# A change to a kernel

A Trainium2 kernel in raw Bass. Each change is traced through the code before it is run; then its result is given, and at the end why.

## The inputs

From the reference program:

~~~python
D_MODEL = 1024
BATCH = 1
SEQ = 256
DEPTH = 1
DEC_BATCH = 8
DEC_SEQ = 1
PAST_LEN = 256
PAGE_SIZE = 128
HEAD_DIM = 64
N_HEADS = D_MODEL // HEAD_DIM
ATTN_WIDTH = N_HEADS * HEAD_DIM
ROT_DIM = HEAD_DIM // 4
ROPE_THETA = 500000.0
MOBA_BLOCK = 256
MOBA_TOPK = 3
Q_CHUNK = 64
SSM_HEAD_DIM = 64
SSM_WIDTH = D_MODEL
SSM_HEADS = SSM_WIDTH // SSM_HEAD_DIM
SSM_GROUPS = 2
D_STATE = 128
CONV_W = 4
SSD_CHUNK = 128
CONV_DIM = SSM_WIDTH + 2 * SSM_GROUPS * D_STATE
MIX_WIDTH = ATTN_WIDTH + SSM_WIDTH
IN_COLS = 3 * ATTN_WIDTH + SSM_WIDTH + CONV_DIM + SSM_HEADS
PEER_HEADS = 8
PEER_NKEYS = 128
PEER_EXPERTS = PEER_NKEYS * PEER_NKEYS
PEER_QDIM = 256
PEER_TOPK = 16
PEER_CHUNK = 256
EPS = 1e-6
NEG_INF = -1e30
kernel_name = 'hybrid_moba_ssd_peer_step'
~~~

The reference program's inputs, by name, type and shape:

~~~text
x_prompt: float32 [1, 256, 1024]
x_sample: float32 [8, 1, 1024]
cache_k: float32 [1, 20, 128, 16, 64]
cache_v: float32 [1, 20, 128, 16, 64]
page_table: int32 [8, 2]
state_conv: float32 [1, 8, 3, 1536]
state_ssm: float32 [1, 8, 16, 64, 128]
g_mix: float32 [1, 1024]
w_in: float32 [1, 1024, 5648]
conv_w: float32 [1, 4, 1536]
conv_b: float32 [1, 1536]
dt_bias: float32 [1, 16]
a_log: float32 [1, 16]
d_skip: float32 [1, 16]
g_attn: float32 [1, 1024]
g_ssd: float32 [1, 1024]
w_out: float32 [1, 2048, 1024]
g_ffn: float32 [1, 1024]
peer_wq: float32 [1, 1024, 2048]
peer_keys: float32 [1, 8, 2, 128, 128]
peer_u: float32 [1, 16384, 1024]
peer_v: float32 [1, 16384, 1024]
g_final: float32 [1024]
~~~

## The kernel

This version passes the check below. Parts that the changes do not touch are left out, as marked.

~~~python
import math
from contextlib import ExitStack
import numpy as np
import concourse.bass as bass
from concourse import mybir
ALU = mybir.AluOpType
ACT = mybir.ActivationFunctionType
F32 = mybir.dt.float32
F32R = mybir.dt.float32r
BF16 = mybir.dt.bfloat16
U32 = mybir.dt.uint32
I32 = mybir.dt.int32
AX_X = mybir.AxisListType.X
P = 128
D = 1024
KD = D // P
TP = 256
NB = 8
NT = TP + NB
TT = TP // P
TILES = TT + 1
HD = 64
NH = 16
PAST = 256
PAGE = 128
NPG = PAST // PAGE
ROT = HD // 4
GROUPS = 2
CONV_W = 4
CONV_CH = 12
# ... lines 31 to 33 left out
PROJ = 4 * KD + CONV_CH
MIXC = 2 * KD
PH = 8
NKEY = 128
TOPK = 16
RING = 4
HS, NS = 4, 6
N_IN, N_OUT, N_Q = PROJ, KD * MIXC // KD, 2 * PH
EPS = 1e-6
SCALE = HD ** -0.5
NEG = -1e30
GRP = 4
NG = NKEY // GRP
PIECE = 4 * P
RAW = 8
# ... lines 49 to 55 stand in the diff
C_SWAP = C_LAST
C_HM = C_CM + P
C_SB = C_HM + NH
C_ALL = C_SB + NB
(P_GMIX, P_CW, P_CB, P_DSK, P_GAT, P_GSSD, P_GFFN, P_GFIN, P_DTB, P_ALOG) = np.cumsum(
    [0, KD, CONV_CH * CONV_W, CONV_CH, KD, KD, KD, KD, KD, 1]).tolist()
P_ALL = P_ALOG + 1
def constants():
# ... lines 64 to 66 left out
    half = ROT // 2
# ... lines 68 to 90 left out
def build(nc, t):
    ctx = ExitStack()
    with ctx:
        def sb(name, shape, dt=F32, where=ctx):
            return where.enter_context(nc.sbuf_tensor(name, shape, dt))
        def ps(name, where, shape=(P, 512)):
            return where.enter_context(nc.psum_tensor(name, list(shape), F32))
        stage_sems = []
        def sem(name):
            stage_sems.append(nc.alloc_semaphore(name=name))
            return stage_sems[-1]
# ... lines 102 to 108 left out
        par = sb("par", [P, P_ALL])
        ring = sb("ring", [P, RING, KD, P])
        res = sb("res", [P, KD, NT])
        rffn = sb("rffn", [P, NT])
        ig = sb("ig", [P, 3, NT])
        ident = cst[:, C_ID:C_ID + P]
        ones = cst[:, C_ONE:C_ONE + P]
# ... lines 116 to 120 left out
            def link(*ins):
                for x in ins:
                    x.then_inc(s, 1)
                n[0] += len(ins)
                eng.wait_ge(s, n[0])
# ... lines 126 to 128 left out
            def link(*ins):
                for x in ins:
                    x.then_inc(s, 1)
                n[0] += len(ins)
                eng.wait_ge(s, base + n[0])
            return link
        def opened(eng, *sems):
            for s in sems:
                eng.sem_inc(s, 1)
# ... lines 138 to 166 left out
        row = sb("row", [NH, 2, TP], where=st)
# ... lines 168 to 176 left out
        def part(flat, at, *shape):
            n = math.prod(shape)
            names = "abcde"[:len(shape)]
            flat = flat[:, at:at + n]
            if len(shape) == 1:
                return flat
            return flat.rearrange(f"p ({' '.join(names)}) -> p {' '.join(names)}", **dict(zip(names[1:], shape[1:])))
# ... lines 184 to 189 left out
        spot = 2 * GROUPS * NB * P
# ... lines 191 to 218 left out
        outs = [0]
        def store(eng, dst, src, n=1):
            outs[0] += n
            return eng.dma_start(dst, src).then_inc(out_done, 16)
# ... lines 223 to 235 left out
        rows, x_turned, bcd, x_copied, xw_ready, d_ready, eb_ready, e_ready, w_ready, hb_ready, h0_copied, h1_done, y_ready, y_done = map(
            sem, ("rows", "x_turned", "bcd", "x_copied", "xw_ready", "d_ready", "eb_ready", "e_ready", "w_ready", "hb_ready",
                  "h0_copied", "h1_done", "y_ready", "y_done"))
# ... lines 239 to 252 left out
        CT = [CONV_CH - 4 + n for n in range(4)] + list(range(KD))
        N_PAGES = 2 * NB * NPG
        with nc.Block() as block:
            @block.sync
            def _(sp):
# ... lines 258 to 272 left out
                def page(n):
# ... lines 274 to 276 left out
                    at = sp.value_load(ptab[0:1, b * NPG + g:b * NPG + g + 1], min_val=0, max_val=t["n_pool"] - 1)
# ... lines 278 to 592 left out
            def _(act):
# ... lines 594 to 603 left out
                def copy(i):
                    at = CT[i] if i < CONV_CH else (Q0, K0, V0, Z0)[(i - CONV_CH) % 4] + (i - CONV_CH) // 4
                    act.wait_ge(ring_used[i % RING], i // RING + 2)
                    nc.scalar.copy(proj[:, at, :], pj[i % 2][:, 0:NT]).then_inc(pj_copied, 1)
# ... lines 608 to 690 left out
                def sample_exps(b):
                    act.wait_ge(max6, b + 1)
                    nc.scalar.activation(p6[:, b], (swb, yb)[b % 2][0:NH, 0:PAST], ACT.Exp, bias=s6[:, 2, b:b + 1], scale=SCALE,
                                         accum_out=s6[:, 3, b:b + 1])
# ... lines 695 to 722 left out
            def _(dve):
# ... lines 724 to 729 left out
                def link(*ins):
                    for x in ins:
                        n = mark(x)
                    dve.wait_ge(own, n)
# ... lines 734 to 792 left out
                for k in range(TT):
                    last = acs[:, (k + 1) * P - 1:(k + 1) * P]
# ... lines 795 to 810 left out
                for k in range(TT):
                    at = k * GROUPS * P
# ... lines 813 to 819 left out
                def head_rows(c):
                    if c:
                        dve.wait_ge(bcd, c)
                    for j in range(2):
                        at = C_ID + 2 * c + j
                        ins = nc.vector.tensor_scalar(row[:, j], acs[:], cst[0:NH, at:at + 1], None, ALU.mult)
                    ins.then_inc(rows, 1)
                def ssd_in(c):
# ... lines 828 to 830 left out
                    for k in range(TT):
                        te = tokh[:, k, 2, 2 * c:2 * c + 2].unsqueeze(2).broadcast_to([P, 2, HD])
                        ins = nc.vector.tensor_tensor(xw[:, k].rearrange("p (j f) -> p j f", j=2),
# ... lines 834 to 836 left out
                    for j in range(2):
                        for k in range(TT):
                            ins = nc.vector.tensor_scalar(dec[:, j, k * P:(k + 1) * P], bcp[:, j * TP + k * P:j * TP + (k + 1) * P],
                                                          tokh[:, k, 0, 2 * c + j:2 * c + j + 1], 0.0, ALU.subtract, ALU.min)
                    ins.then_inc(d_ready, 1)
                def ssd_weights(c):
                    g = c * GROUPS // KD
                    for j in range(2):
# ... lines 845 to 850 left out
                        ins = nc.vector.tensor_tensor(cs[:, j], eb[:, j], proj[:, C0 + g, P:TP], ALU.mult)
                    ins.then_inc(w_ready, 1)
                def ssd_state(c):
                    dve.wait_ge(h0_copied, c + 1)
                    for j in range(2):
                        f = slice(j * HD, (j + 1) * HD)
                        ins = nc.vector.scalar_tensor_tensor(out=h1[:, c, f], in0=h0[:, f], scalar=eb[:, j, P - 1:P],
# ... lines 858 to 860 left out
                def ssd_out(c):
                    dve.wait_ge(y_ready, c + 1)
                    for j in range(2):
                        r = slice(j * HD, (j + 1) * HD)
                        ins = nc.vector.scalar_tensor_tensor(out=mix[r, c + KD, 0:TP], in0=proj[r, c + X0, 0:TP],
# ... lines 866 to 877 left out
                def rope(c, n):
                    at = (Q0, K0)[n] + c
# ... lines 880 to 882 left out
                    first = mark(nc.vector.tensor_tensor(tmp[:, 0], proj[:, at, :], rope_c, ALU.mult))
# ... lines 884 to 887 left out
                def masked(c):
                    at = []
# ... lines 890 to 1005 left out
                for d in range(KD):
                    i = N_IN + 6 + d if d < 6 else N_IN + 2 * d + 1
                    dve.wait_ge(ring_used[i % RING], i // RING + 2)
                    nc.vector.tensor_tensor(res[:, d, :], res[:, d, :], out_bank[d][:, 0:NT], ALU.add).then_inc(res_done, 1)
                dve.wait_ge(res_done, KD)
        st.close()
        recycle()
        N_U = NPIECE // 2
# ... lines 1014 to 1035 stand in the diff
                    return flat
                return flat.rearrange(f"p ({' '.join(names)}) -> p {' '.join(names)}", **dict(zip(names[1:], shape[1:])))
            xn = view(KD, NT)
# ... lines 1039 to 1049 left out
            ab = view(2, TT, PH + 1, TOPK).bitcast(U32)
            abf = view(2, TT, PH + 1, TOPK)
            rs = view(TT, PH + 1)
# ... lines 1053 to 1066 stand in the diff
                "scaled", "sq8_done", "sum8", "var8", "root8", "sumt", "srep_done", "roott"))
            (keys_in, cleared, xn_done, x_split, sm_moved, found_done, exp8, sub8, g_done, back, turned8,
# ... lines 1069 to 1082 stand in the diff
                @block.sync
                def _(sp):
                    sp.dma_start(keys, t["keys"]).then_inc(keys_in, 16)
                    with sp.Fori(base + 1, base + N_Q // RING) as i:
                        load_ring(sp, i)
                    for r in range(RAW):
                        sp.wait_ge(ring_used[r // 2], base + N_Q // RING + 1)
                        sp.dma_start(raw[:, r], t["uv"][r]).then_inc(raw_full[r], 16)
                    for b in range(2):
                        sp.wait_ge(sc_copied[b], 4 * N_Q // RING + 1)
                    for h in range(PH):
                        sp.dma_start(scs2[h * NB:(h + 1) * NB], scs[0:NB, 2 * h:2 * h + 2]).then_inc(sm_moved, 16)
                    def stream(first, end):
                        with sp.Fori(first, end) as i:
                            for r in range(RAW):
                                sp.wait_ge(lo_done, i * RAW + (r - RAW + 1))
                                sp.dma_start(raw[:, r], t["uv"][i * RAW + r]).then_inc(raw_full[r], 16)
                    stream(1, R0 // 4 - 1)
                    sp.wait_ge(g_done, 2)
# ... lines 1102 to 1119 stand in the diff
                    def square_sums():
                        pe.wait_ge(sq8_done, KD)
# ... lines 1122 to 1127 stand in the diff
                        for n in range(TT + 1):
                            of = rffn[0:1, n * P:(n + 1) * P] if n < TT else srep[0:1]
                            mm = nc.tensor.matmul(stb[0:of.shape[1], n:n + 1], of, ones[0:1, 0:1], start=True, stop=True)
                        mm.then_inc(sumt, 1)
                    for i in range(N_Q // RING):
                        for kind, s in order:
# ... lines 1134 to 1141 left out
                            else:
# ... lines 1143 to 1146 left out
                                for k in range(TILES):
                                    n = min(P, NT - k * P)
                                    mm = nc.tensor.matmul(scb[b][0:n, k * P:(k + 1) * P], qst[:, s, k * P:k * P + n],
                                                          keys[:, i * RING + s, :], start=True, stop=True)
                                mm.then_inc(sc_ready[b], 1)
                            if i == 0 and (kind, s) == ("q", 1):
# ... lines 1153 to 1160 stand in the diff
                            r = 2 * j + a
                            pe.wait_ge(hi_done, turn * RAW + (r + 1))
                            for n, (m, x) in enumerate(((0, 0), (0, 1), (1, 0))):
                                if m == 1:
                                    pe.wait_ge(lo_done, turn * RAW + (r + 1))
# ... lines 1166 to 1169 left out
                            mm.then_inc(used, 1)
                    def route(m):
                        if m >= 2:
                            pe.wait_ge(g_kept, m - 1)
                        pe.wait_ge(g_b, m + 1)
                        for j in range(TG):
# ... lines 1176 to 1196 stand in the diff
                        for j in range(4):
                            up(i, j)
                    pe.wait_ge(found_done, 4)
                    pe.wait_ge(g_done, 2)
                    pe.wait_ge(back, 16 * PH)
                    for n in range(3):
                        if n == 2:
                            pe.wait_ge(ig_done, 1)
# ... lines 1205 to 1208 left out
                                            ).then_inc(turned8, 1)
                    for s in range(LATE):
                        up((R0 + s) // 4, (R0 + s) % 4)
# ... lines 1212 to 1225 stand in the diff
                    def high(piece):
                        r = piece % RAW
                        act.wait_ge(raw_full[r], 16 * (piece // RAW) + 16)
                        if piece >= HL:
                            act.wait_ge(used, piece - HL + 1)
                        nc.scalar.copy(hl[:, r % HL, 0], raw[:, r]).then_inc(hi_done, 1)
                    for k in range(KD):
                        nc.scalar.activation(sq8[:, k], res[:, k], ACT.Square).then_inc(sq8_done, 1)
                    for i in range(N_Q // RING):
                        for kind, s in order:
                            b = s % 2
                            if kind == "q":
                                act.wait_ge(ring_used[s], i + (base + 2))
                                act.wait_ge(sc_ready[b], i * 2 + 1)
                                nc.scalar.copy(qst[:, s], qb[s][:, 0:NT]).then_inc(q_copied[s], 1)
# ... lines 1241 to 1246 stand in the diff
                                    nc.scalar.copy(rtok[0:PH * NB, TT:TT + 1], stb[0:PH * NB, TT:TT + 1]).then_inc(roott, 1)
                            else:
                                act.wait_ge(sc_ready[b], i * 2 + (s // 2 + 2))
                                nc.scalar.copy(scp[:, i * RING + s].rearrange("p t n -> p (t n)"), scb[b][:, 0:TP]
                                               ).then_inc(sc_copied[b], 1)
                                nc.scalar.copy(scs[0:NB, i * RING + s, :], scb[b][0:NB, TP:TP + P]).then_inc(sc_copied[b], 1)
# ... lines 1253 to 1255 left out
                    nc.scalar.copy(akey, iota).then_inc(key_laid, 1)
                    def gelu(row):
                        act.wait_ge(used, 2 * row + 2)
                        src, cut = ub[row % 2], TG * min(max(row - R0, 0), NTG)
                        if row == R0:
# ... lines 1261 to 1268 stand in the diff
                    def keep(m):
                        act.wait_ge(g_out, m + 1)
                        nc.scalar.copy(acts[:, R0 + m + 1:NKEY, m * TG:(m + 1) * TG].rearrange("p c t -> p t c"),
                                       rb[m % 2][:].rearrange("p (t c) -> p t c", t=TG)[:, :, R0 + m + 1:NKEY]).then_inc(g_kept, 1)
# ... lines 1273 to 1281 left out
                    def weighted_high(g, n):
                        if g == 0:
                            act.wait_ge(used, N_U)
                            act.wait_ge(g_out, NTG)
                            act.wait_ge(row_done, LATE - 1)
                        else:
                            act.wait_ge(used, g * RAW + (N_U - RAW))
                        nc.scalar.copy(split[:, g % 2, 2 * n], acts[:, g * GRP + n, :]).then_inc(wg_hi, 1)
                    for n in range(GRP):
                        weighted_high(0, n)
                    for g in range(NG):
                        for n in range(RAW):
                            piece = N_U + HL + g * RAW + n
                            if piece < NPIECE:
# ... lines 1296 to 1307 stand in the diff
                        nc.vector.tensor_scalar(xn[:, k], res[:, k], par[:, P_GFFN + k:P_GFFN + k + 1], None, ALU.mult
                                                ).then_inc(scaled, 1)
                    nc.vector.memset(siu[:, :, :, PH], 0).then_inc(cleared, 1)
# ... lines 1311 to 1313 left out
                    for n in range(BR):
                        w = BW // BR
                        nc.vector.tensor_scalar(bkey[:, n, 0:w], iota[:, 0:w], float(n * w), None, ALU.add).then_inc(cleared, 1)
                    dve.wait_ge(cleared, 4 + BR)
                    nc.vector.tensor_copy(tick[:, 1:2], tick[:, 0:1]).then_inc(x_split, 1)
# ... lines 1319 to 1321 left out
                    nc.vector.reciprocal(rffn[:], rffn[:]).then_inc(var8, 1)
                    def split_x():
                        dve.wait_ge(root8, 1)
                        nc.vector.tensor_copy(srep[0:1].rearrange("p (h b) -> p h b", h=PH), rffn[0:1, TP:NT].unsqueeze(1).broadcast_to([1, PH, NB])
                                              ).then_inc(srep_done, 1)
# ... lines 1327 to 1335 stand in the diff
                        link(*[nc.vector.max_index(idx[:, 0:8], val[:, 0:8], src) for src, spare, val, idx in lanes])
                        link(*[nc.vector.match_replace(spare, val[:, 0:8], src, -3e38) for src, spare, val, idx in lanes])
                        link(*[nc.vector.max(val[:, 8:16], spare) for src, spare, val, idx in lanes])
# ... lines 1339 to 1380 left out
                    nc.vector.reciprocal(rs, rs).then_inc(g_done, 1)
# ... lines 1382 to 1384 left out
                    for n in range(3):
                        dve.wait_ge(turned8, n + 1)
# ... lines 1387 to 1392 stand in the diff
                        ts = slice(m * TG, (m + 1) * TG)
                        nc.vector.tensor_tensor(av[:, m % 2], akey.unsqueeze(1).broadcast_to([P, TG, P]),
                                                ig[:, 1, ts].unsqueeze(2).broadcast_to([P, TG, P]), ALU.is_equal)
                        for j in range(TG):
                            at = m * TG + j
                            hot = nc.vector.tensor_scalar(bv[:, m % 2, j], bkey[:, :, 0:BW // BR], ig[:, 0, at:at + 1],
                                                          ig[:, 2, at:at + 1], ALU.is_equal, ALU.mult)
                        hot.then_inc(g_b, 1)
                    def weigh(m):
                        dve.wait_ge(g_mm, m + 1)
                        dve.wait_ge(gelu_done, R0 + m + 1)
# ... lines 1404 to 1406 left out
                    def finish(row):
                        cut = TG * min(row - R0, NTG)
                        dve.wait_ge(gelu_done, row + 1)
                        dve.wait_ge(g_kept, min(row - R0, NTG))
                        nc.vector.tensor_tensor(acts[:, row, 0:cut], acts[:, row, 0:cut], gtmp[:, row % 2, 0:cut],
                                                ALU.mult).then_inc(row_done, 1)
# ... lines 1413 to 1421 left out
                    def parts(g, p):
                        for s in range(GRP):
# ... lines 1424 to 1453 stand in the diff
    x = {k: np.asarray(v) for k, v in inputs.items()}
    n_pool = x["cache_k"].shape[1]
    col = lambda a: np.ascontiguousarray(a.reshape(-1, P).T)
# ... lines 1457 to 1465 left out
    par = np.zeros((P, P_ALL), np.float32)
    for at, v in ((P_GMIX, col(x["g_mix"][0])), (P_CB, col(x["conv_b"][0])), (P_DSK, col(np.repeat(x["d_skip"][0], HD))),
                  (P_GAT, col(x["g_attn"][0])), (P_GSSD, col(x["g_ssd"][0])), (P_GFFN, col(x["g_ffn"][0])),
                  (P_GFIN, col(x["g_final"])),
                  (P_CW, x["conv_w"][0].T.reshape(CONV_CH, P, CONV_W).transpose(1, 0, 2).reshape(P, -1))):
        par[:, at:at + v.shape[1]] = v
    par[0:NH, P_DTB], par[0:NH, P_ALOG] = x["dt_bias"][0], x["a_log"][0]
    ins = {
# ... lines 1474 to 1477 left out
        "keys": x["peer_keys"][0].reshape(2 * PH, NKEY, P).transpose(2, 0, 1),
        "state_conv": x["state_conv"][0].reshape(NB, CONV_W - 1, CONV_CH, P).transpose(3, 2, 0, 1),
        "state_ssm": x["state_ssm"][0].reshape(NB, KD, P, P).transpose(2, 1, 0, 3),
# ... lines 1481 to 1491 stand in the diff
    arrays = {}
    for name, a in ins.items():
        a = np.ascontiguousarray(a)
        arrays[f"in_{name}"] = a
# ... lines 1496 to 1504 stand in the diff
    conv_p = np.asarray(r["out_conv_p"]).transpose(2, 1, 0).reshape(1, 1, CONV_W - 1, -1)
    conv_s = np.asarray(r["out_conv_s"]).transpose(2, 3, 1, 0).reshape(1, NB, CONV_W - 1, -1)
# ... lines 1507 to 1511 left out
~~~

## The check

Each version is built for the chip and then run in the instruction-level simulator with its race detector on. The run must end, and the outputs must be finite and agree with the reference within bounds. A version can fail by a data race, a semaphore race, a deadlock, NaN or inf, wrong values, a read of memory that it has not written, or a refusal by the build. The simulator fills memory that was never written with NaN and refuses most reads of bytes that still belong to an earlier tile.

## Change 1, to the kernel above

~~~diff
--- before.py
+++ after.py
@@ -49,7 +49,11 @@
 HL = 4
 NPIECE = 2 * NKEY * D // PIECE
 TG = 4
-NTG = NT // TG
+NTG = TP // TG
+GS = 12
+GD = 16
+GX = 28
+LO_V = (3, 7)
 R0 = 60
 BR, BW = 5, 130
 C_ID, C_ONE, C_IOTA, C_LAST, C_ROPC, C_ROPS, C_AM, C_CM = np.cumsum([0, P, P, P, P, NT, NT, 3 * P]).tolist()
@@ -1014,22 +1018,32 @@
         MT = TT * P
         LATE = NKEY - R0
         with ExitStack() as s8:
-            split = sb("split", [P, 2, KD, NT], F32R, where=s8)
-            acts = sb("acts", [P, NKEY, NT], where=s8)
+            split = sb("split", [P, 2, KD, TP], F32R, where=s8)
+            acts = sb("acts", [P, NKEY, TP], where=s8)
             hl = sb("hl", [P, HL, 2, PIECE], F32R, where=s8)
             av = sb("av", [P, 2, TG, P], where=s8)
             bv = sb("bv", [P, 2, TG, BW], where=s8)
             bkey = sb("bkey", [P, BR, BW // BR + 2], where=s8)
-            gtmp = sb("gtmp", [P, 2, NT], where=s8)
+            gtmp = sb("gtmp", [P, 2, TP], where=s8)
             warm = sb("warm", [P, 1], where=s8)
-            sq10, y10 = acts[:, 0:KD], acts[:, KD:2 * KD]
+            xst = sb("xst", [NB, D], where=s8)
+            eidx = sb("eidx", [P, NB], I32, where=s8)
+            hdot = sb("hdot", [P, 2, NB], where=s8)
+            wz = sb("wz", [P, NB, NB], where=s8)
+            ss = sb("ss", [P, TILES, 2], where=s8)
+            rs10 = sb("rs10", [P, TILES], where=s8)
+            head = acts[:].rearrange("p r n -> p (r n)")
+            rows8 = part(head, 0, NB, D)
+            xb, prod = part(head, NB * D, 2, D), part(head, (NB + 2) * D, D)
+            gfin, y10 = part(head, (NB + 3) * D, D), part(head, (NB + 4) * D, TILES, D)
+            sqd = part(head, (NB + 4 + TILES) * D, D)
             tail = acts[:, R0:NKEY].rearrange("p r n -> p (r n)")
             spot = [0]
             def view(*shape):
                 n = math.prod(shape)
                 at = spot[0]
                 spot[0] += n
-                assert spot[0] <= LATE * NT
+                assert spot[0] <= LATE * TP
                 names = "abcde"[:len(shape)]
                 flat = tail[:, at:at + n]
                 if len(shape) == 1:
@@ -1053,14 +1067,14 @@
             tick = view(2)
             rtok = view(TT + 1)
             srep = view(PH * NB)
-            sq8, xs = acts[:, 0:KD], acts[:, KD:2 * KD]
+            sq8, xs = part(head, 0, KD, NT), part(head, KD * NT, KD, NT)
             found = view(3, TT, PH + 1, TOPK)
             fsm = keys[0:NB, 0:3].rearrange("p n (h k) -> p n h k", h=PH)
             raw = ring[:].rearrange("p (a s) k n -> p (a s k n)", a=1).rearrange("p (r n) -> p r n", r=RAW)
             bank = [ps(f"bank{i}", s8) for i in range(8)]
             qb, scb, tb = bank[4:8], bank[2:4], bank[4:6]
             s8b, stb = bank[0], bank[1]
-            ub, rb, vb = bank[0:2], bank[2:4], bank[4:8]
+            ub, rb, acc, smp = bank[0:2], bank[2:4], bank[4:8], bank[0:2]
             akey = bank[7][:, 0:P]
             sib = [part(bank[6], 0, 2, PH + 1, TOPK), part(bank[7], P, 2, PH + 1, TOPK)]
             scaled, sq8_done, sum8, var8, root8, sumt, srep_done, roott = map(sem, (
@@ -1069,14 +1083,17 @@
              ig_done, key_laid) = map(sem, (
                  "keys_in", "cleared", "xn_done", "x_split", "sm_moved", "found_done", "exp8", "sub8",
                  "g_done", "back", "turned8", "ig_done", "key_laid"))
-            squared10, sum10, var10, root10, y_done = map(sem, ("squared10", "sum10", "var10", "root10", "y10_done"))
+            (xst_ready, xst_done, eidx_done, u_in, x_in8, dot_done, gelu_s, wz_zero, wz_done, v_in, smp_done, gfin_in, acc_done, sq10, var10, root10,
+             y_done, lo_dve, x_kept) = map(sem, (
+                 "xst_ready", "xst_done", "eidx_done", "u_in", "x_in8", "dot_done", "gelu_s", "wz_zero", "wz_done", "v_in", "smp_done",
+                 "gfin_in", "acc_done", "sq10", "var10", "root10", "y10_done", "lo_dve", "x_kept"))
             q_copied = [sem(f"q_copied{i}") for i in range(RING)]
             sc_ready = [sem(f"sc_ready{i}") for i in range(2)]
             sc_copied = [sem(f"sc_copied{i}") for i in range(2)]
             raw_full = [sem(f"raw_full{i}") for i in range(RAW)]
-            (hi_done, lo_done, used, gelu_done, g_b, g_mm, g_out, g_kept, row_done, wg_hi, wg_done, acc_done) = map(sem, (
-                "hi_done", "lo_done", "piece_used", "gelu_done", "g_b", "g_mm", "g_out", "g_kept", "row_done", "wg_hi", "wg_done",
-                "acc_done"))
+            (hi_done, lo_done, used, gelu_done, g_b, g_mm, g_out, g_kept, row_done, wg_hi, wg_done) = map(sem, (
+                "hi_done", "lo_done", "piece_used", "gelu_done", "g_b", "g_mm", "g_out", "g_kept", "row_done", "wg_hi", "wg_done"))
+            LO_P = [r for r in range(RAW) if r not in LO_V]
             base = (N_IN + N_OUT) // RING
             order = [("q", 0), ("q", 1), ("s", 0), ("q", 2), ("s", 1), ("q", 3), ("s", 2), ("s", 3)]
             with nc.Block() as block:
@@ -1102,18 +1119,74 @@
                     sp.wait_ge(found_done, 4)
                     for h in range(PH):
                         sp.dma_start(fsm[:, :, h], found[h * NB:(h + 1) * NB, :, 0, PH]).then_inc(back, 16)
-                    stream(R0 // 4 - 1, NPIECE // RAW)
-                    for n in range(4):
-                        sp.wait_ge(y_done, 2 * n + 2)
-                        store(sp, t["y_out"][:, 2 * n:2 * n + 2], y10[:, 2 * n:2 * n + 2])
+                    stream(R0 // 4 - 1, N_U // RAW)
+                    def v_piece(g, r):
+                        return t["v_rows"][bass.ds(g * GRP + r // 2, 1)].rearrange("a p n -> p (a n)")[:, r % 2 * (D // 2):(r % 2 + 1) * (D // 2)]
+                    for r in range(RAW):
+                        sp.wait_ge(lo_done, N_U - RAW + r + 1)
+                        sp.dma_start(raw[:, r], v_piece(0, r)).then_inc(raw_full[r], 16)
+                    def v_stream(first, end):
+                        with sp.Fori(first, end) as i:
+                            for r in range(RAW):
+                                if r in LO_V:
+                                    sp.wait_ge(lo_dve, i * len(LO_V) + (LO_V.index(r) + 1 - len(LO_V)))
+                                else:
+                                    sp.wait_ge(lo_done, i * len(LO_P) + (N_U + LO_P.index(r) + 1 - len(LO_P)))
+                                sp.dma_start(raw[:, r], v_piece(i, r)).then_inc(raw_full[r], 16)
+                    sp.wait_ge(xst_done, 2)
+                    sp.dma_start(t["x_rows"], xst[:]).then_inc(x_kept, 16)
+                    v_stream(1, GS + 2)
+                    sp.wait_ge(x_kept, 16)
+                    for b in range(NB):
+                        if b == 0:
+                            sp.wait_ge(wg_done, GRP * GS)
+                            sp.wait_ge(wg_hi, GRP * GS)
+                            sp.dma_start(gfin, t["g_fin"]).then_inc(gfin_in, 16)
+                        if b >= 2:
+                            sp.wait_ge(dot_done, b - 1)
+                        sp.dma_start(xb[:, b % 2], t["x_rows"][b:b + 1].broadcast_to([P, D])).then_inc(x_in8, 16)
+                        if b == 1:
+                            v_stream(GS + 2, GD + 2)
+                        if b >= 2:
+                            v_stream(GD + b, GD + b + 1)
+                    v_stream(GD + NB, NG)
+                    for n in range(2 * TT + 2):
+                        k, half = (TT, n) if n < 2 else ((n - 2) // 2, n % 2)
+                        rows = NB if k == TT else P
+                        sp.wait_ge(y_done, n + 1)
+                        store(sp, t["y_out"][k * P:k * P + rows, half * (D // 2):(half + 1) * (D // 2)],
+                              y10[0:rows, k, half * (D // 2):(half + 1) * (D // 2)])
                     sp.wait_ge(out_done, 16 * outs[0])
                 @block.gpsimd
                 def _(pool):
-                    with pool.Fori(0, NPIECE // RAW) as i:
+                    def low(piece, r):
+                        pool.wait_ge(hi_done, piece + 1)
+                        nc.gpsimd.tensor_tensor(hl[:, r % HL, 1], raw[:, r], hl[:, r % HL, 0].bitcast(F32),
+                                                ALU.subtract).then_inc(lo_done, 1)
+                    def v_lows(first, end):
+                        with pool.Fori(first, end) as i:
+                            for r in LO_P:
+                                low(i * RAW + (N_U + r), r)
+                    with pool.Fori(0, N_U // RAW) as i:
                         for r in range(RAW):
-                            pool.wait_ge(hi_done, i * RAW + (r + 1))
-                            nc.gpsimd.tensor_tensor(hl[:, r % HL, 1], raw[:, r], hl[:, r % HL, 0].bitcast(F32),
-                                                    ALU.subtract).then_inc(lo_done, 1)
+                            low(i * RAW + r, r)
+                    v_lows(0, GS)
+                    pool.wait_ge(wg_done, GRP * GS)
+                    pool.wait_ge(wg_hi, GRP * GS)
+                    pool.wait_ge(eidx_done, 1)
+                    for b in range(NB):
+                        nc.gpsimd.indirect_dma_start(rows8[:, b], None, t["u_rows"], bass.IndirectOffsetOnAxis(ap=eidx[:, b:b + 1], axis=0)
+                                                     ).then_inc(u_in, 16)
+                        if b % 4 == 3:
+                            v_lows(GS + b // 4, GS + b // 4 + 1)
+                    v_lows(GS + 2, GD + NB)
+                    for b in range(NB):
+                        pool.wait_ge(dot_done, b + 1)
+                        nc.gpsimd.indirect_dma_start(rows8[:, b], None, t["v_flat"], bass.IndirectOffsetOnAxis(ap=eidx[:, b:b + 1], axis=0)
+                                                     ).then_inc(v_in, 16)
+                        if b % 4 == 3:
+                            v_lows(GD + NB + b // 4, GD + NB + b // 4 + 1)
+                    v_lows(GD + NB + 2, NG)
                 @block.tensor
                 def _(pe):
                     opened(pe, *sc_ready)
@@ -1122,6 +1195,12 @@
                         for k in range(KD):
                             mm = nc.tensor.matmul(s8b[:, 0:NT], ones, sq8[:, k], start=(k == 0), stop=(k == KD - 1))
                         mm.then_inc(sum8, 1)
+                    def turn_samples():
+                        pe.wait_ge(xn_done, 1)
+                        pe.wait_ge(roott, 2)
+                        for k in range(KD):
+                            nc.tensor.transpose(smp[k // 4][0:NB, k % 4 * P:(k % 4 + 1) * P], xs[:, k, TP:NT], ident
+                                                ).then_inc(xst_ready, 1)
                     def scales_by_token():
                         pe.wait_ge(root8, 1)
                         pe.wait_ge(srep_done, 1)
@@ -1153,8 +1232,10 @@
                                 square_sums()
                             if i == 2 and (kind, s) == ("q", 1):
                                 scales_by_token()
+                            if i == 3 and (kind, s) == ("q", 1):
+                                turn_samples()
                     def up(turn, j, wait=True):
-                        out = ub[j % 2][:, 0:NT]
+                        out = ub[j % 2][:, 0:TP]
                         if wait:
                             pe.wait_ge(gelu_done, turn * 4 + (j - 1))
                         for a in range(2):
@@ -1176,21 +1257,44 @@
                             mm = nc.tensor.matmul(rb[m % 2][:, j * P:(j + 1) * P], av[:, m % 2, j], bv[:, m % 2, j, 0:P],
                                                   start=True, stop=True)
                         mm.then_inc(g_mm, 1)
-                    def down(g, p):
-                        pe.wait_ge(wg_done, g * GRP + GRP)
-                        for d in range(KD):
-                            pe.wait_ge(acc_done, g * KD + (d - 3 + 4))
-                            pe.wait_ge(hi_done, g * RAW + (d + 1 + N_U))
-                            out = vb[d % 4][:, 0:NT]
-                            for n, (m, x) in enumerate(((0, 0), (0, 1), (1, 0))):
-                                if m == 1:
-                                    pe.wait_ge(lo_done, g * RAW + (d + 1 + N_U))
-                                for s in range(GRP):
-                                    mm = nc.tensor.matmul(out, hl[:, d % HL, m, s * P:(s + 1) * P], split[:, p, 2 * s + x],
-                                                          start=(s == 0 and n == 0), stop=(s == GRP - 1 and n == 2))
-                            mm.then_inc(used, 1)
+                    def down(g, p, last=False):
+                        for s in range(GRP):
+                            pe.wait_ge(wg_done, g * GRP + (s + 1))
+                            for half in range(2):
+                                r = 2 * s + half
+                                end = last and s == GRP - 1
+                                pe.wait_ge(hi_done, g * RAW + (N_U + r + 1))
+                                for a, m in ((0, 0), (1, 0), (0, 1)):
+                                    if m == 1:
+                                        if r in LO_V:
+                                            pe.wait_ge(lo_dve, g * len(LO_V) + (LO_V.index(r) + 1))
+                                        else:
+                                            pe.wait_ge(lo_done, g * len(LO_P) + (N_U + LO_P.index(r) + 1))
+                                    for k in range(TT):
+                                        mm = nc.tensor.matmul(acc[2 * k + half][:], split[:, p, 2 * s + a, k * P:(k + 1) * P],
+                                                              hl[:, r % HL, m], start=False, stop=(end and m == 1))
+                                        if end and m == 1:
+                                            mm.then_inc(acc_done, 1)
+                                if end:
+                                    continue
+                                mm.then_inc(used, 1)
+                    def residual(out, rows, at):
+                        for k in range(KD):
+                            nc.tensor.matmul(out[k // 4][0:rows, k % 4 * P:(k % 4 + 1) * P], res[:, k, at:at + rows], ident,
+                                             start=(k % 4 == 0), stop=False)
+                    def samples():
+                        pe.wait_ge(gelu_done, NKEY)
+                        residual(smp, NB, TP)
+                        pe.wait_ge(wz_done, 1)
+                        for b in range(NB):
+                            pe.wait_ge(v_in, 16 * (b + 1))
+                            for half in range(2):
+                                mm = nc.tensor.matmul(smp[half][0:NB], wz[:, b], rows8[:, b, half * (D // 2):(half + 1) * (D // 2)],
+                                                      start=False, stop=(b == NB - 1))
+                        mm.then_inc(smp_done, 1)
                     pe.wait_ge(x_split, 3)
                     pe.wait_ge(roott, 2)
+                    pe.wait_ge(xst_done, 2)
                     for j in range(4):
                         up(0, j, wait=j > 1)
                     with pe.Fori(1, R0 // 4) as i:
@@ -1212,14 +1316,15 @@
                         if s < NTG:
                             route(s)
                     pe.wait_ge(row_done, LATE - 1)
-                    opened(pe, *[acc_done] * 4)
-                    with pe.Fori(0, NG // 2) as i:
+                    pe.wait_ge(ig_done, 3)
+                    for k in range(TT):
+                        residual(acc[2 * k:2 * k + 2], P, k * P)
+                    with pe.Fori(0, GX // 2) as i:
                         for p in range(2):
                             down(i * 2 + p, p)
-                    for k in range(KD):
-                        pe.wait_ge(squared10, k + 1)
-                        mm = nc.tensor.matmul(rb[0][:, 0:NT], ones, sq10[:, k], start=(k == 0), stop=(k == KD - 1))
-                    mm.then_inc(sum10, 1)
+                    samples()
+                    for g in range(GX, NG):
+                        down(g, g % 2, g == NG - 1)
                 @block.scalar
                 def _(act):
                     opened(act, *q_copied, *sc_copied)
@@ -1241,6 +1346,10 @@
                                 if i == 0 and s == 2:
                                     act.wait_ge(var8, 1)
                                     nc.scalar.activation(rffn[:], rffn[:], ACT.Sqrt).then_inc(root8, 1)
+                                if i == N_Q // RING - 1 and s == 2:
+                                    for half in range(2):
+                                        act.wait_ge(xst_ready, 4 * half + 4)
+                                        nc.scalar.copy(xst[:, half * (D // 2):(half + 1) * (D // 2)], smp[half][0:NB]).then_inc(xst_done, 1)
                                 if i == 2 and s == 2:
                                     act.wait_ge(sumt, 1)
                                     nc.scalar.copy(rtok[:, 0:TT], stb[:, 0:TT]).then_inc(roott, 1)
@@ -1261,8 +1370,8 @@
                             act.wait_ge(ig_done, 3)
                         if row > R0 + 2:
                             act.wait_ge(row_done, row - R0 - 2)
-                        if cut < NT:
-                            ins = nc.scalar.activation(acts[:, row, cut:NT], src[:, cut:NT], ACT.Gelu)
+                        if cut < TP:
+                            ins = nc.scalar.activation(acts[:, row, cut:TP], src[:, cut:TP], ACT.Gelu)
                         if cut:
                             ins = nc.scalar.activation(gtmp[:, row % 2, 0:cut], src[:, 0:cut], ACT.Gelu)
                         ins.then_inc(gelu_done, 1)
@@ -1296,12 +1405,25 @@
                                 high(piece)
                             if n < GRP and g < NG - 1:
                                 weighted_high(g + 1, n)
+                        if g == GD + NB:
+                            act.wait_ge(dot_done, NB)
+                            nc.scalar.activation(hdot[:, 1], hdot[:, 0], ACT.Gelu).then_inc(gelu_s, 1)
                     nc.scalar.activation(warm[:], ones[:, 0:1], ACT.Sqrt)
-                    for d in range(KD):
-                        act.wait_ge(acc_done, (NG - 1) * KD + 4 + d + 1)
-                        nc.scalar.activation(sq10[:, d], res[:, d], ACT.Square).then_inc(squared10, 1)
+                    act.wait_ge(smp_done, 1)
+                    for half in range(2):
+                        nc.scalar.activation(sqd[0:NB, half * (D // 2):(half + 1) * (D // 2)], smp[half][0:NB], ACT.Square,
+                                             accum_out=ss[0:NB, TT, half:half + 1]).then_inc(sq10, 1)
                     act.wait_ge(var10, 1)
-                    nc.scalar.activation(gtmp[:, 0], gtmp[:, 1], ACT.Sqrt).then_inc(root10, 1)
+                    nc.scalar.activation(rs10[0:NB, TT:TT + 1], rs10[0:NB, TT:TT + 1], ACT.Sqrt).then_inc(root10, 1)
+                    act.wait_ge(sq10, 2)
+                    for n, (k, half) in enumerate(((0, 0), (1, 0), (0, 1), (1, 1))):
+                        act.wait_ge(acc_done, n + 1)
+                        nc.scalar.activation(prod[:, 0:D // 2], acc[2 * k + half][:], ACT.Square, accum_out=ss[:, k, half:half + 1]
+                                             ).then_inc(sq10, 1)
+                        act.wait_ge(sq10, n + 3)
+                        if half:
+                            act.wait_ge(var10, k + 2)
+                            nc.scalar.activation(rs10[:, k:k + 1], rs10[:, k:k + 1], ACT.Sqrt).then_inc(root10, 1)
                 @block.vector
                 def _(dve):
                     for k in range(KD):
@@ -1327,9 +1449,9 @@
                         dve.wait_ge(scaled, KD)
                         nc.vector.tensor_tensor(xs, xn, rffn[:].unsqueeze(1).broadcast_to([P, KD, NT]), ALU.mult).then_inc(xn_done, 1)
                         dve.wait_ge(xn_done, 1)
-                        nc.vector.tensor_copy(split[:, 0], xs).then_inc(x_split, 1)
+                        nc.vector.tensor_copy(split[:, 0], xs[:, :, 0:TP]).then_inc(x_split, 1)
                         dve.wait_ge(x_split, 2)
-                        nc.vector.tensor_tensor(split[:, 1], xs, split[:, 0].bitcast(F32), ALU.subtract).then_inc(x_split, 1)
+                        nc.vector.tensor_tensor(split[:, 1], xs[:, :, 0:TP], split[:, 0].bitcast(F32), ALU.subtract).then_inc(x_split, 1)
                     split_x()
                     def top16(lanes):
                         link(*[nc.vector.max(val[:, 0:8], src) for src, spare, val, idx in lanes])
@@ -1387,6 +1509,9 @@
                         nc.vector.tensor_copy(ig[:, n], tb[n % 2][:, 0:NT]).then_inc(ig_done, 1)
                     dve.wait_ge(ig_done, 3)
                     dve.wait_ge(key_laid, 1)
+                    nc.vector.scalar_tensor_tensor(out=eidx[:], in0=ig[:, 0, TP:NT], scalar=float(P), in1=ig[:, 1, TP:NT],
+                                                   op0=ALU.mult, op1=ALU.add).then_inc(eidx_done, 1)
+                    nc.vector.memset(wz[:], 0.0).then_inc(wz_zero, 1)
                     def one_hots(m):
                         if m >= 2:
                             dve.wait_ge(g_mm, m - 1)
@@ -1424,30 +1549,54 @@
                             dve.wait_ge(wg_hi, g * GRP + (s + 1))
                             nc.vector.tensor_tensor(split[:, p, 2 * s + 1], acts[:, g * GRP + s, :], split[:, p, 2 * s].bitcast(F32),
                                                     ALU.subtract).then_inc(wg_done, 1)
-                    def add(g, ds):
-                        for d in ds:
-                            dve.wait_ge(used, g * RAW + (d + 1 + N_U))
-                            nc.vector.tensor_tensor(res[:, d], res[:, d], vb[d % 4][:, 0:NT], ALU.add).then_inc(acc_done, 1)
+                    def low(g, n):
+                        r = LO_V[n]
+                        dve.wait_ge(hi_done, g * RAW + (N_U + r + 1))
+                        nc.vector.tensor_tensor(hl[:, r % HL, 1], raw[:, r], hl[:, r % HL, 0].bitcast(F32), ALU.subtract).then_inc(lo_dve, 1)
+                    def dot(b):
+                        dve.wait_ge(u_in, 16 * (b + 1))
+                        dve.wait_ge(x_in8, 16 * (b + 1))
+                        link(nc.vector.tensor_tensor(prod, rows8[:, b], xb[:, b % 2], ALU.mult))
+                        nc.vector.tensor_reduce(hdot[:, 0, b:b + 1], prod, AX_X, ALU.add).then_inc(dot_done, 1)
+                        dve.wait_ge(dot_done, b + 1)
                     dve.wait_ge(row_done, LATE - 1)
                     dve.wait_ge(g_out, NTG)
                     parts(0, 0)
-                    with dve.Fori(0, NG // 2 - 1) as i:
+                    with dve.Fori(0, GD // 2) as i:
                         for p in range(2):
-                            add(i * 2 + p, range(2))
+                            low(i * 2 + p, 0)
                             parts(i * 2 + (p + 1), 1 - p)
-                            add(i * 2 + p, range(2, 8))
-                    add(NG - 2, range(2))
-                    parts(NG - 1, 1)
-                    add(NG - 2, range(2, 8))
-                    add(NG - 1, range(8))
-                    dve.wait_ge(sum10, 1)
-                    link(nc.vector.tensor_scalar(gtmp[:, 1], rb[0][:, 0:NT], 1.0 / D, EPS, ALU.mult, ALU.add))
-                    nc.vector.reciprocal(gtmp[:, 1], gtmp[:, 1]).then_inc(var10, 1)
-                    dve.wait_ge(root10, 1)
-                    dve.wait_ge(acc_done, NG * KD + 4)
-                    for k in range(KD):
-                        nc.vector.scalar_tensor_tensor(out=y10[:, k], in0=res[:, k], scalar=par[:, P_GFIN + k:P_GFIN + k + 1],
-                                                       in1=gtmp[:, 0], op0=ALU.mult, op1=ALU.mult).then_inc(y_done, 1)
+                            low(i * 2 + p, 1)
+                    for g in range(GD, NG):
+                        low(g, 0)
+                        if g < NG - 1:
+                            parts(g + 1, 1 - g % 2)
+                        if GD <= g < GD + NB:
+                            dot(g - GD)
+                        low(g, 1)
+                        if g == GD + NB + 1:
+                            dve.wait_ge(gelu_s, 1)
+                            dve.wait_ge(wz_zero, 1)
+                            nc.vector.tensor_tensor(wz[:].rearrange("p a b -> p (a b)")[:, ::NB + 1], hdot[:, 1], ig[:, 2, TP:NT], ALU.mult
+                                                    ).then_inc(wz_done, 1)
+                    def norm(k, rows, n):
+                        dve.wait_ge(sq10, n)
+                        link(nc.vector.tensor_tensor(rs10[0:rows, k:k + 1], ss[0:rows, k, 0:1], ss[0:rows, k, 1:2], ALU.add))
+                        link(nc.vector.tensor_scalar(rs10[0:rows, k:k + 1], rs10[0:rows, k:k + 1], 1.0 / D, EPS, ALU.mult, ALU.add))
+                        nc.vector.reciprocal(rs10[0:rows, k:k + 1], rs10[0:rows, k:k + 1]).then_inc(var10, 1)
+                    def scale(k, rows, n, out):
+                        dve.wait_ge(root10, n)
+                        for half in range(2):
+                            at = slice(half * (D // 2), (half + 1) * (D // 2))
+                            nc.vector.scalar_tensor_tensor(out=y10[0:rows, k, at], in0=out[half][0:rows], scalar=rs10[0:rows, k:k + 1],
+                                                           in1=gfin[0:rows, at], op0=ALU.mult, op1=ALU.mult).then_inc(y_done, 1)
+                    dve.wait_ge(gfin_in, 16)
+                    norm(TT, NB, 2)
+                    scale(TT, NB, 1, smp)
+                    norm(0, P, 5)
+                    scale(0, P, 2, acc[0:2])
+                    norm(1, P, 6)
+                    scale(1, P, 3, acc[2:4])
 def kernel(**inputs):
     import concourse.bacc as _bacc
     from concourse.bass_utils import run_bass_kernel_spmd as _run
@@ -1481,11 +1630,12 @@
         "page_table": x["page_table"].astype(np.int32).reshape(1, -1),
         "cache_k": x["cache_k"][0].reshape(n_pool, PAGE, KD, P).transpose(0, 3, 2, 1).reshape(n_pool, P, D),
         "cache_v": x["cache_v"][0].reshape(n_pool, PAGE, D),
-        "uv": np.concatenate([
-            x["peer_u"][0].reshape(NKEY, P, 2, KD // 2, P).transpose(0, 2, 4, 3, 1).reshape(-1, P, PIECE),
-            x["peer_v"][0].reshape(NG, GRP, P, KD, P).transpose(0, 3, 2, 1, 4).reshape(-1, P, PIECE)]),
+        "uv": x["peer_u"][0].reshape(NKEY, P, 2, KD // 2, P).transpose(0, 2, 4, 3, 1).reshape(-1, P, PIECE),
+        "u_rows": x["peer_u"][0].reshape(NKEY * P, D),
+        "v_rows": x["peer_v"][0].reshape(NKEY, P, D),
+        "g_fin": np.broadcast_to(x["g_final"], (P, D)),
     }
-    outs = {"y_out": (P, KD, NT), "k_out": (P, KD, NT), "v_out": (P, KD, NT), "conv_p": (P, CONV_CH, CONV_W - 1),
+    outs = {"y_out": (NT, D), "k_out": (P, KD, NT), "v_out": (P, KD, NT), "conv_p": (P, CONV_CH, CONV_W - 1),
             "conv_s": (P, CONV_CH, NB, CONV_W - 1), "ssm_p": (P, KD, P), "ssm_s": (P, KD, NB, P)}
     nc = _bacc.Bacc("TRN2", target_bir_lowering=False, num_devices=1)
     t = {"n_pool": n_pool}
@@ -1496,9 +1646,12 @@
         t[name] = nc.dram_tensor(f"in_{name}", a.shape, mybir.dt.from_np(a.dtype), kind="ExternalInput").ap()
     for name, shape in outs.items():
         t[name] = nc.dram_tensor(f"out_{name}", shape, F32, kind="ExternalOutput").ap()
+    t["x_rows"] = nc.dram_tensor("x_rows", (NB, D), F32, kind="Internal").ap()
+    t["v_flat"] = t["v_rows"].rearrange("c p n -> (c p) n")
     build(nc, t)
     r = _run(nc, [arrays], core_ids=[0]).results[0]
-    tok = {n: np.asarray(r[f"out_{n}"]).transpose(2, 1, 0).reshape(NT, D) for n in ("y_out", "k_out", "v_out")}
+    tok = {n: np.asarray(r[f"out_{n}"]).transpose(2, 1, 0).reshape(NT, D) for n in ("k_out", "v_out")}
+    tok["y_out"] = np.asarray(r["out_y_out"])
     heads = lambda a: (a[:TP].reshape(1, 1, TP, NH, HD), a[TP:].reshape(1, NB, 1, NH, HD))
     k_p, k_s = heads(tok["k_out"])
     v_p, v_s = heads(tok["v_out"])
~~~

### Trace

1. The hunks, in order.
- Constants: `NTG` goes from 66 to 64; new `GS`=12, `GD`=16, `GX`=28, `LO_V`=(3,7).
- Buffers: `split`, `acts`, `gtmp` narrow to `TP`; new `xst`, `eidx`, `hdot`, `wz`, `ss`, `rs10`; `rows8`, `xb`, `prod`, `gfin`, `y10`, `sqd` alias `acts`.
- `sq8`, `xs` re-cut from `head`; `acc`=banks 4-7, `smp`=banks 0-1.
- New semaphores, among them `u_in`, `x_in8`, `v_in`, `dot_done`, `lo_dve`, `x_kept`; `LO_P`=[0,1,2,4,5,6].
- SP: `v_stream`, store to `x_rows`, broadcast loads into `xb`, new stores.
- Pool: `v_lows`, gathers into `rows8`.
- PE: `turn_samples`, new `down`, `residual`, `samples`.
- ACT: `xst` copies, Gelu of `hdot`, squares with `accum_out`.
- DVE: `eidx`, `wz`, `low`, `dot`, `norm`, `scale`.
- Host: `u_rows`, `v_rows`, `g_fin`, `x_rows`, `v_flat`, new `y_out` shape.

2. Constants. `NPIECE`=2·128·1024/512=512, `N_U`=256, `NG`=32, `LATE`=68, `N_Q`//`RING`=4. `used` reaches 256 after 128 rows of two pieces, matching `act.wait_ge(used, N_U)`.

3. Aliases in `acts`, rows of 256 elements. `rows8` covers 0..8191 (rows 0-31), `xb` rows 32-39, `prod` 40-43, `gfin` 44-47, `y10` 48-59, `sqd` 60-63. Are rows 0-47 free when rewritten? Their last readers are `weighted_high` and `parts` for groups 0-11. SP and Pool wait `wg_done` ≥ 48 and `wg_hi` ≥ 48, which is exactly those groups. `prod` is written behind `u_in`, which follows Pool's waits. `y10` and `sqd` come after every `parts`. The tail shrinks to 68·256=17408 elements; part of the `view` list is left out, so its assertion cannot be summed.

4. `turn_samples` overwrites banks 0 and 1, which are `s8b` and `stb`. `xn_done` follows `root8`, `var8` and so the read of `s8b`; `roott` ≥ 2 follows both ACT copies of `stb`. ACT waits `xst_ready` ≥ 4 for bank 0 while PE writes bank 1, then ≥ 8. The first `up` into these banks waits `xst_done` ≥ 2. `xs` (elements 2112..4223) is overwritten by Gelu rows only after that. The banks change hands in order.

5. Low-part counts. Pool adds 256 in the u loop, then six per group; DVE adds two per group on `lo_dve`. SP trip i=1, r=0 waits `lo_done` ≥ 6+256+1−6=257, the low of group 0 piece 0. r=3 waits `lo_dve` ≥ 2+0+1−2=1. PE group 31, r=6 waits 186+256+6=448=256+32·6; r=7 waits `lo_dve` ≥ 64. SP covers groups 0, 1-13, 14-17, 18-23 (b=2..7), 24-31. Pool covers 0-11, 12, 13, 14-23, 24, 25, 26-31. No group is missed or doubled.

6. A cycle? SP streams groups up to 13, needing lows of group 12 from Pool, which first waits `wg_done` ≥ 48. `parts(11)` runs in DVE group 10 and needs only earlier pieces. At b=2 SP waits `dot_done` ≥ 1, raised in DVE group 16, with groups up to 17 already issued. b=7 needs `dot(5)` in group 21, with 22 issued. Pool's v gathers wait dots 1..8 after the lows of group 23, which SP issues in b=7; `dot(7)` needs no Pool low of group 24. PE `samples()` after group 27 needs `wz_done` from DVE group 25 and `gelu_s` from ACT group 24. Nothing waits in a ring.

7. `x_in8`. SP issues `sp.dma_start(xb[:, b % 2], ...).then_inc(x_in8, 16)` for b=0 and then b=1. The only wait, `sp.wait_ge(dot_done, b - 1)`, stands under `if b >= 2`, so both loads are in flight together on one semaphore. `dot(0)` waits `dve.wait_ge(x_in8, 16)` and reads `xb[:, 0]`. Can 16 be reached without load 0 complete? The Trainium skill, "DMA: Bandwidth & Descriptors", states that each engine posts its own +1, that HWDGE completion is not FIFO per issuing engine, and that with two DMAs in flight on one semaphore the later one's completions can fill the count. So 16 can come from load 1 or a mix. DVE does wait on later SP transfers through `raw_full` and `hi_done`. The pattern repeats: load 2 is issued after `dot_done` ≥ 1, without a wait on `x_in8` for load 1. By the counts of `x_in8` alone, this wait is ambiguous.

8. `u_in`. Pool issues eight `indirect_dma_start(rows8[:, b], ...)...then_inc(u_in, 16)` with no wait on `u_in` between them; b=0..3 go back to back. `dot(b)` waits `u_in` ≥ 16·(b+1). For b=0 the value 16 can be made up of increments from any of eight gathers; only b=7 (128) is the full count. Pool first waits on `dot_done` after all eight are issued. This wait is ambiguous; the gathers are issued earlier than step 7's loads or alongside them, and `dot(0)` meets it first.

9. `v_in`. Gather b waits `dot_done` ≥ b+1, which protects the read of `rows8[:, b]`, but not completion of gather b−1. All dots are done by group 23, so the gathers overlap, and `pe.wait_ge(v_in, 16 * (b + 1))` is ambiguous for b<7: a second instance. `x_kept` and `gfin_in` each carry one DMA and are waited at 16, the full count.

10. PSUM accumulation. `residual` sets `start` at k=0 and k=4, the first write to each bank; the other three find cleared bits in disjoint columns and overwrite, the idiom the Trainium skill, "PSUM — Partial Sum Buffer", gives as working. `down` then adds 512 columns, one bank. Banks 4-5 (`tb`) are released by `ig_done` ≥ 3, `akey` in bank 7 by the last `route` following `g_b`; `smp` by `gelu_done` ≥ 128. `acc_done` order in the last group is (half 0: k 0, 1), (half 1: k 0, 1), matching ACT's list.

11. Final stage on one bank. ACT reads `acc[0]` (n=0), `acc[2]`, `acc[1]`; `scale(0)` follows `root10` ≥ 2, after `sq10` ≥ 5, and reads banks 4-5 while ACT reads bank 7. `scale(TT)` follows `sq10` ≥ 2. ACT's dummy write to `prod` follows `dot_done` ≥ 8. `y_done` counts 1-2 samples, 3-6 tiles, as SP expects.

12. Build. `eidx` is an int32 SBUF output below 16384, exact in fp32. Each `scalar_tensor_tensor` in `scale` has one PSUM tensor. About fourteen semaphores are added; the total is not printed. SBUF shrinks by about 4.6 KiB from narrowing and gains about 4.4 KiB, nearly level. No printed operand breaks a stated rule.

13. Weighing. Counts, banks and aliases close. Steps 8 and 9 each show a partial wait on a semaphore that several unordered DMAs raise, present in the program on every schedule. The first reached is `dot(0)` with `u_in` ≥ 16. The detector could name the resulting read of `rows8[:, 0]` as a data race, but the wait itself comes first. The forecast is a semaphore race.

Verdict before the run: it fails with a semaphore race (chance of passing: 10 in 100).

### Result

The version failed with a semaphore race.

~~~text
SemaphoreRace: DVE (I-11793) waits for semaphore $133 u_in >= 16, which can be met by Pool (I-4259) (incremented it to 16) and also by Pool (I-4299) (incremented it to 128): on hardware the wait may pass after either.
~~~

## Trying a fix

Steps 8 and 9 found this fault. DVE's `dot(0)` waits for `u_in >= 16`; Pool's first gather can give 16, but increments of the gather that brings the total to 128 can too. Full totals cure `u_in` and `v_in`; `x_in8` gets one semaphore per `xb` slot.

~~~diff
--- before.py
+++ after.py
@@ -1084,7 +1084,8 @@
                  "keys_in", "cleared", "xn_done", "x_split", "sm_moved", "found_done", "exp8", "sub8",
                  "g_done", "back", "turned8", "ig_done", "key_laid"))
-            (xst_ready, xst_done, eidx_done, u_in, x_in8, dot_done, gelu_s, wz_zero, wz_done, v_in, smp_done, gfin_in, acc_done, sq10, var10, root10,
+            x_in8 = [sem(f"x_in8{i}") for i in range(2)]
+            (xst_ready, xst_done, eidx_done, u_in, dot_done, gelu_s, wz_zero, wz_done, v_in, smp_done, gfin_in, acc_done, sq10, var10, root10,
              y_done, lo_dve, x_kept) = map(sem, (
-                 "xst_ready", "xst_done", "eidx_done", "u_in", "x_in8", "dot_done", "gelu_s", "wz_zero", "wz_done", "v_in", "smp_done",
+                 "xst_ready", "xst_done", "eidx_done", "u_in", "dot_done", "gelu_s", "wz_zero", "wz_done", "v_in", "smp_done",
                  "gfin_in", "acc_done", "sq10", "var10", "root10", "y10_done", "lo_dve", "x_kept"))
             q_copied = [sem(f"q_copied{i}") for i in range(RING)]
@@ -1145,5 +1146,5 @@
                         if b >= 2:
                             sp.wait_ge(dot_done, b - 1)
-                        sp.dma_start(xb[:, b % 2], t["x_rows"][b:b + 1].broadcast_to([P, D])).then_inc(x_in8, 16)
+                        sp.dma_start(xb[:, b % 2], t["x_rows"][b:b + 1].broadcast_to([P, D])).then_inc(x_in8[b % 2], 16)
                         if b == 1:
                             v_stream(GS + 2, GD + 2)
@@ -1288,5 +1289,5 @@
                         pe.wait_ge(wz_done, 1)
                         for b in range(NB):
-                            pe.wait_ge(v_in, 16 * (b + 1))
+                            pe.wait_ge(v_in, 16 * NB)
                             for half in range(2):
                                 mm = nc.tensor.matmul(smp[half][0:NB], wz[:, b], rows8[:, b, half * (D // 2):(half + 1) * (D // 2)],
@@ -1555,6 +1556,6 @@
                         nc.vector.tensor_tensor(hl[:, r % HL, 1], raw[:, r], hl[:, r % HL, 0].bitcast(F32), ALU.subtract).then_inc(lo_dve, 1)
                     def dot(b):
-                        dve.wait_ge(u_in, 16 * (b + 1))
-                        dve.wait_ge(x_in8, 16 * (b + 1))
+                        dve.wait_ge(u_in, 16 * NB)
+                        dve.wait_ge(x_in8[b % 2], 16 * (b // 2 + 1))
                         link(nc.vector.tensor_tensor(prod, rows8[:, b], xb[:, b % 2], ALU.mult))
                         nc.vector.tensor_reduce(hdot[:, 0, b:b + 1], prod, AX_X, ALU.add).then_inc(dot_done, 1)
~~~

Both gather waits now need 128, which only all eight can give. Pool issues the u gathers before DVE group 16 is needed, and the v gathers before the lows of group 25, so no ring of waits appears. Each `x_in8` slot carries one load at a time, because load b follows `dot(b - 2)`. One semaphore is added. The first fault may have hidden a later one in the final stage or in left-out lines, but a pass is likely. Chance of passing: 82 in 100.

The patched version passed the check.

The run confirms the full totals and the two `x_in8` slots together; no hunk was run alone, and the patched version was not run on a chip. The patch cures the fault but adds more order than needed: `dot(0)` now waits for all eight u gathers, and PE for all eight v gathers before its first sample matmul, so overlap with later gathers is given up. The double buffer `xb` keeps its overlap.

## Why change 1 failed

The rule is from the Trainium skill, "DMA: Bandwidth & Descriptors": for a DMA issued from Pool each of the 16 engines posts its own +1, so DMAs in flight on one semaphore can together reach a partial count, and only the full count shows that the data has landed. That page reports stale partitions on trn2, so a chip could multiply a partly landed `rows8[:, 0]`. Before the change, the `raw` loads had one semaphore per slot, `raw_full[r]`; the sample gathers did not exist.

The trace in hindsight. Step 8 decided it. The exact figure behind step 12's "About fourteen semaphores are added" is this: nineteen names replace five and `acc_done` leaves the other list, a net 13. Its SBUF figures hold: the new buffers take 4096+32+64+256+24+12 = 4484 bytes, 4.38 KiB, against 512+4096+64 = 4672 bytes, 4.56 KiB, freed in `split`, `acts` and `gtmp`. Steps 3 and 12 rested on left-out lines; the build accepted the `view` assertion, the space and the semaphore total. The fault of step 9 was not reported separately; the patched version mends it as well.

To carry over. When a change adds a loop of DMAs that raise one semaphore and a consumer waits for 16·(b+1), check that DMA b is known complete before DMA b+1 is issued. Without that, wait for a count that takes in every DMA that may be in flight on the semaphore, or give each slot in flight its own semaphore.
